# A change to a kernel

A Trainium2 kernel in raw Bass. Each change is traced through the code before it is run; then its result is given, and at the end why.

## The inputs

From the reference program:

~~~python
D_MODEL = 1024
BATCH = 1
SEQ = 128
DEPTH = 2
DEC_BATCH = 1
DEC_SEQ = 512
PAST_LEN = 128
GRID_W = 64
HEAD_DIM = 64
Q_BLOCK = 128
EPS = 1e-6
ROPE_THETA = 10000.0
MIX_WIDTH = D_MODEL
N_EVEN = (DEPTH + 1) // 2
N_ODD = DEPTH // 2
POOL_WINDOWS = (2, 4, 8, 16)
POOL_GROUPS = len(POOL_WINDOWS)
POOL_WIDTH = MIX_WIDTH // 4
POOL_GW = POOL_WIDTH // POOL_GROUPS
B_HEADS = (MIX_WIDTH - POOL_WIDTH) // HEAD_DIM
B_KV = B_HEADS // 3
EVEN_SIZES = (POOL_WIDTH, B_HEADS * HEAD_DIM, B_KV * HEAD_DIM, B_KV * HEAD_DIM)
C_HEADS = MIX_WIDTH // 2 // HEAD_DIM
C_KV = C_HEADS // 4
C_WINDOW = 128
D_HEADS = MIX_WIDTH // 2 // HEAD_DIM
NA_ROWS = 8
NA_COLS = 16
ODD_SIZES = (C_HEADS * HEAD_DIM, C_KV * HEAD_DIM, C_KV * HEAD_DIM,
             D_HEADS * HEAD_DIM, D_HEADS * HEAD_DIM, D_HEADS * HEAD_DIM)
D_FF = 2816
CONV_W = 3
kernel_name = 'hybrid_diffusion_prefix_trunk_step'
~~~

The reference program's inputs, by name, type and shape:

~~~text
x_prompt: float32 [1, 128, 1024]
x_sample: float32 [1, 512, 1024]
cache_b_k: float32 [1, 1, 128, 4, 64]
cache_b_v: float32 [1, 1, 128, 4, 64]
cache_c_k: float32 [1, 1, 128, 2, 64]
cache_c_v: float32 [1, 1, 128, 2, 64]
cache_d_k: float32 [1, 1, 128, 8, 64]
cache_d_v: float32 [1, 1, 128, 8, 64]
c: float32 [1, 1024]
c_ctx: float32 [1024]
w_mod: float32 [2, 1024, 6144]
b_mod: float32 [2, 6144]
g_mix_pre: float32 [2, 1024]
g_mix_post: float32 [2, 1024]
g_ffn_pre: float32 [2, 1024]
g_ffn_post: float32 [2, 1024]
w_in_even: float32 [1, 1024, 1536]
w_pool: float32 [1, 4, 64, 64]
pool_scale: float32 [1, 256]
g_q_b: float32 [1, 64]
g_k_b: float32 [1, 64]
w_in_odd: float32 [1, 1024, 2304]
sink_c: float32 [1, 8]
rpb_d: float32 [1, 8, 15, 31]
w_mix_out: float32 [2, 1024, 1024]
w_ffn_in: float32 [2, 1024, 5632]
w_ffn_conv: float32 [2, 3, 5632]
w_ffn_out: float32 [2, 2816, 1024]
~~~

## The kernel

This version passes the check below. Parts that the changes do not touch are left out, as marked.

~~~python
from contextlib import ExitStack
import concourse.bass as bass
from concourse import mybir
from concourse.alu_op_type import AluOpType as ALU
F32 = mybir.dt.float32
F32R = mybir.dt.float32r
ACT = mybir.ActivationFunctionType
AX = mybir.AxisListType
P = 128
D = 1024
KD = D // P
NS = 512
NP = 128
NT = NS + NP
HT = NT // 2
DH = 64
SCALE = DH ** -0.5
EPS = 1e-6
FH = 11
PAD = 8
AW = PAD + NS + 2 * PAD + NP + PAD
AP0 = PAD + NS + 2 * PAD
UW = 1 + NS + 2 + NP + 1
# ... lines 24 to 26 left out
SLOT = FH * P
CTX0, PR0 = NS, NS + NP
POOL_STEPS = 18
RPB = 15 * 64
UNITS = {}
NU = 0
for _l, _in in ((0, 12), (1, 18)):
    for _kind, _count in (("in", _in), ("mix", 8), ("fin0", 22), ("fout0", 8), ("fin1", 22), ("fout1", 8)):
        UNITS[(_l, _kind)] = (NU, _count)
        NU += _count
PHASES = list(UNITS)
# ... lines 38 to 40 left out
class Job:
    def __init__(self, kind, step):
# ... lines 43 to 52 left out
        self.kctx = PR0 if self.prompt else CTX0
        self.latent = 8 * self.pair + min(step % JOBS, 8)
# ... lines 55 to 68 left out
def kchunks(phase):
    return FH if phase[1].startswith("fout") else KD
def program(nc, a, o):
    with ExitStack() as ctx:
# ... lines 73 to 82 left out
        def sem(name):
            return ctx.enter_context(nc.semaphore(name))
# ... lines 85 to 87 left out
        whi = sb("whi", [P, 2, SLOT], F32R)
        wlo = sb("wlo", [P, 2, SLOT], F32R)
        region_h = place[0]
        hh = sb("hh", [P, KD, NT], F32R)
        hl = sb("hl", [P, KD, NT], F32R)
# ... lines 93 to 100 left out
        ident = sb("ident", [P, P])
        onesd = sb("onesd", [P, P])
        hsel = sb("hsel", [P, 8, 16])
        wpool = sb("wpool", [P, 2, P])
# ... lines 105 to 114 left out
        pscale = small[:, 0:2]
# ... lines 116 to 139 left out
        qk = over("qk", [P, 13, 6 * P])
        v = over("v", [P, 6, NT])
        assert pos[0] <= region_f + 2 * FH * NT * 4
        osb = y[:, :, :].rearrange("p k n -> p (k n)").rearrange("p (t d) -> p t d", t=5)
# ... lines 144 to 158 left out
        pfo = [work[:, i * AW:i * AW + NT] for i in range(2)]
        icnt = ring(4 * AW, 2, NT)
# ... lines 161 to 163 left out
        fsh, ft1, ft2 = (ring(1024 * i, 2, NS, yf) for i in range(3))
        fqn = ring(3072, 2, NS, yf)
        qkf = qk[:, :, :].rearrange("p k n -> p (k n)")
        fback = qkf[0:16, 6144:6144 + 8 * P]
        fstd = qkf[0:16, 7168:7168 + NT]
        frec = qkf[0:16, 7808:7808 + NT]
        ps = ctx.enter_context(nc.psum_tensor("ps", [P, 8, 512], F32))
        psf = ps[:, :, :].rearrange("p b n -> p (b n)")
        bankA = [ps[:, 0, 0:HT], ps[:, 2, 0:HT]]
# ... lines 173 to 178 stand in the diff
        s_raw = [sem("weights_loaded_0"), sem("weights_loaded_1")]
        s_hi = sem("weights_hi")
        s_lo = sem("weights_lo")
        s_unit = sem("unit_multiplied")
        s_fa = sem("first_half_read")
        s_fb = sem("second_half_read")
        s_const = sem("constants_loaded")
        s_ctx = sem("cached_context_loaded")
        s_ctx1 = sem("cached_context_1_loaded")
# ... lines 188 to 216 left out
        s_fn = sem("head_normed")
# ... lines 218 to 220 left out
        s_fro = sem("rope_done")
# ... lines 222 to 235 left out
        s_oe = sem("attention_out_ready")
        s_otp = sem("out_turned")
        s_pf = sem("pool_out_scaled")
        s_oth = sem("mix_in_hi")
        s_otl = sem("mix_in_lo")
# ... lines 241 to 252 left out
        def slot(t, s, k):
            return t[:, s, k * P:(k + 1) * P]
        CONSTS = [("cos", cos[:, :]), ("sin", sin[:, :]), ("maskc", maskc[:, :]), ("maskd", maskd[:, :]),
                  ("ident", ident[:, :]), ("onesd", onesd[:, :]), ("hsel", hsel[:, :, :]), ("fback", fback), ("wpool", wpool[:, :, :]), ("sel", sel[:, :]),
# ... lines 257 to 261 left out
        def part(t, k, f, n):
            return t[:, bass.ds(k, 1), f:f + n].rearrange("p a n -> p (a n)")
        def scores_of(job, s):
            if job.split:
                return ps[:, 2 * s:2 * s + 2, 0:HT]
            return psf[:, 1024 * s + job.lo:1024 * s + NT]
        def mod_col(layer, part, stream):
            c = 48 * layer + 8 * part
# ... lines 270 to 274 left out
        def _(sp):
# ... lines 276 to 284 left out
            with sp.Fori(1, 24) as it:
# ... lines 286 to 291 left out
            for kk, n in RUNS:
                src = w8 if kk == 8 else w11
                first = 1 if u == 0 else 0
                with sp.Fori(first, n // 2) as h:
                    for s in range(2):
                        sp.wait_ge(s_lo, 2 * h + (u + s - 1))
# ... lines 298 to 305 left out
        def _(act):
            def hi(s, kk, pair):
                act.wait_ge(s_raw[s], 16 * pair + 16)
                act.wait_ge(s_unit, 2 * pair + (s + 1))
                nc.scalar.activation(whi[:, s, 0:kk * P], raw[:, s, 0:kk * P], ACT.Copy).then_inc(s_hi, 1)
            def pairs(phase, evac, skip_first=0):
                u0, n = UNITS[phase]
                nxt = PHASES.index(phase) + 1
                kk = kchunks(phase)
                knext = kchunks(PHASES[nxt]) if nxt < len(PHASES) else None
                def body(h, k2):
                    for s in range(2):
                        act.wait_ge(s_unit, 2 * h + (u0 + s + 3))
                        if k2 is not None:
                            hi(s, k2, h + (u0 // 2 + 1))
                        evac(h, s, 2 * h + (u0 + s))
                return body, n // 2, kk, knext
            def run(phase, evac):
                body, n, kk, knext = pairs(phase, evac)
                if knext == kk:
                    with act.Fori(0, n) as h:
                        body(h, kk)
                else:
                    with act.Fori(0, n - 1) as h:
                        body(h, kk)
                    body(n - 1, knext)
            def copy_a(dst, s):
                nc.scalar.activation(dst, bankA[s], ACT.Copy).then_inc(s_fa, 1)
# ... lines 334 to 343 left out
            def pre_norm(layer, which):
                n = norm_index(layer, which)
                part = 0 if which == 0 else 3
                hidx = 8 * (2 * layer + which // 2)
                deviation(n)
                with act.Fori(0, KD // 2) as h:
                    for s in range(2):
                        act.wait_ge(s_t, 2 * h + (8 * n + s + 1))
                        act.wait_ge(s_hl, 2 * h + (hidx + s + 1))
                        for st, f, t in SEG:
                            last = nc.scalar.activation(
                                hf[s][:, f:t], tn[s][:, f:t], ACT.Identity,
                                scale=coef[:, layer, st, which, bass.ds(2 * h + s, 1)],
                                bias=mod_col(layer, part, st)[:, bass.ds(2 * h + s, 1)])
                        last.then_inc(s_tu, 1)
                        act.wait_ge(s_tu, 2 * h + (8 * n + s + 3))
                        nc.scalar.activation(chunk(hh, 2 * h + s), hf[s], ACT.Copy).then_inc(s_hh, 1)
            def post_norm(layer, which, squares):
                n = norm_index(layer, which)
                deviation(n)
                if squares:
                    with act.Fori(0, 4) as h:
# ... lines 366 to 370 left out
            act.dma_start(qk[:, 6:8, CTX0:PR0], a["kctx0"]).then_inc(s_ctx, 16)
# ... lines 372 to 375 left out
            nc.scalar.activation(cst[:, :, 0:2], csilu[:, :].rearrange("p (k s) -> p k s", s=2),
                                 ACT.Copy).then_inc(s_cst, 1)
            with act.Fori(0, 24) as b:
                for s in range(4):
                    act.wait_ge(s_mraw[s], 16 * b + 16)
                    act.wait_ge(s_mod, 4 * b + s + 1)
                    nc.scalar.activation(mh[:, s % 2, :], mraw[s], ACT.Copy).then_inc(s_mhi, 1)
# ... lines 383 to 386 left out
            with act.Fori(0, 4) as h:
# ... lines 388 to 391 left out
            def unit_pair(pair, dsts, k2=KD):
                for s in range(2):
                    act.wait_ge(s_unit, 2 * pair + (s + 3))
                    hi(s, k2, pair + 1)
                    copy_a(dsts[s], s)
            def value_pair(pair, col):
                act.wait_ge(s_unit, 2 * pair + 4)
                for s in range(2):
                    hi(s, KD, pair + 1)
                nc.scalar.activation(v[:, 0:2, bass.ds(col, 2 * P)], ps[:, 0, :], ACT.Copy).then_inc(s_fa, 2)
            act.wait_ge(s_azero, 1)
            unit_pair(0, [apad[s][:, PAD:PAD + HT] for s in range(2)])
            with act.Fori(0, 4) as h:
                unit_pair(h + 1, [part(qk, 2 * h + s, 0, HT) for s in range(2)])
                for s in range(2):
                    act.wait_ge(s_fa, 2 * h + s + 5)
                    act.wait_ge(s_fb, 2 * h + s + 5)
                    act.nop(nofuse=True)
                    for f, src, n in ((0, 0, NS), (NS, PR0, NP)):
                        nc.scalar.activation(part(y, 2 * h + s, f, n), part(qk, 2 * h + s, src, n),
# ... lines 412 to 415 left out
            value_pair(5, 0)
            def attention(kind):
                g0, its, _ = GROUPS[kind]
                nj, jb = 2 * JOBS, JOBS * g0
                with act.Fori(0, its) as it:
                    for step in range(nj + 1):
                        if step < nj:
# ... lines 423 to 437 left out
                            nc.scalar.activation(dst, src, ACT.Exp, bias=stat8[:, 1, s:s + 1],
                                                 scale=sc, accum_out=stat8[:, 3, s:s + 1]).then_inc(s_p, 1)
                        if step >= 1:
                            job = Job(kind, step - 1)
                            jv = nj * it + (jb + step - 1)
                            if not job.prompt:
                                act.wait_ge(s_pt, jv + 3)
                                act.wait_ge(s_o, jv + 1)
                                nc.scalar.activation(pts[:, (step - 1) % 2, job.lo:NS], ps[:, 4, job.lo:NS],
                                                     ACT.Copy).then_inc(s_pta, 1)
            attention("B")
            def mix_in_hi(n, first_event, dst0, wait_pool=False):
                for c in range(n):
# ... lines 451 to 462 stand in the diff
            def y_phase(phase, norm, copies, squares):
                u0, n = UNITS[phase]
                def f(h, s, u):
                    if copies:
                        copy_a(part(y, 2 * h + s, 0, HT), s)
                    if squares:
                        act.wait_ge(s_fa, u + 3)
                        act.wait_ge(s_fb, u + 3)
                        square(2 * h + s, norm, chunk(y, 2 * h + s), s)
                run(phase, f)
            def ffn_half(layer, half):
                phase = (layer, f"fin{half}")
                u0 = UNITS[phase][0]
                f0 = 22 * layer + FH * half
                def f(h, s, u):
# ... lines 478 to 480 left out
                    act.wait_ge(s_fa, u + 3)
                    act.wait_ge(s_fb, u + 3)
# ... lines 483 to 485 left out
                    nc.scalar.activation(cb[s], ub[s][:, 1:1 + CW], ACT.Copy,
                                         scale=wconv[:, bass.ds(2 * h + (2 * f0 + s), 1), 1]).then_inc(s_c1, 1)
                    if s == 1:
# ... lines 489 to 491 left out
                        nc.scalar.activation(ffh[:, bass.ds(h, 1), :].rearrange("p a n -> p (a n)"), fft,
                                             ACT.Copy).then_inc(s_ffh, 1)
                run(phase, f)
# ... lines 495 to 501 left out
            y_phase((0, "mix"), 1, True, True)
# ... lines 503 to 507 left out
            p1 = UNITS[(1, "in")][0] // 2
            with act.Fori(0, 6) as h:
                unit_pair(h + p1, [part(qk, 2 * h + s, 0, HT) for s in range(2)])
            act.wait_ge(s_unit, 2 * p1 + 12 + 3)
            hi(0, KD, p1 + 7)
            copy_a(qk[:, 12, 0:HT], 0)
            act.wait_ge(s_unit, 2 * p1 + 13 + 3)
            hi(1, KD, p1 + 7)
            nc.scalar.activation(v[:, 0:4, 0:P], latent[1], ACT.Copy).then_inc(s_fa, 1)
            with act.Fori(0, 2) as h:
                value_pair(h + (p1 + 7), 256 * h + P)
# ... lines 519 to 521 left out
            y_phase((1, "mix"), 5, True, True)
# ... lines 523 to 527 left out
        def _(dve):
            V = nc.vector
            def lo(s, kk, u):
                dve.wait_ge(s_hi, u + 1)
                V.tensor_tensor(wlo[:, s, 0:kk * P], raw[:, s, 0:kk * P], whi[:, s, 0:kk * P].bitcast(F32),
                                ALU.subtract).then_inc(s_lo, 1)
            def run(phase, evac):
                u0, n = UNITS[phase]
                nxt = PHASES.index(phase) + 1
                kk = kchunks(phase)
                knext = kchunks(PHASES[nxt]) if nxt < len(PHASES) else None
                def body(h, k2):
                    for s in range(2):
                        u = 2 * h + (u0 + s)
                        dve.wait_ge(s_unit, u + 3)
                        evac(h, s, u, lambda: lo(s, k2, u + 2) if k2 is not None else None)
                if knext == kk:
                    with dve.Fori(0, n // 2) as h:
                        body(h, kk)
                else:
                    with dve.Fori(0, n // 2 - 1) as h:
                        body(h, kk)
                    body(n // 2 - 1, knext)
            def copy_b(dsts, s):
                f = 0
                for dst in dsts:
                    n = HT if len(dsts) == 1 else (NS - HT, NP)[f > 0]
                    last = V.tensor_copy(dst, bankB[s][:, f:f + n])
                    f += n
                last.then_inc(s_fb, 1)
            def unit_pair(pair, dsts, k2=KD):
                for s in range(2):
                    dve.wait_ge(s_unit, 2 * pair + (s + 3))
                    copy_b(dsts[s], s)
                    lo(s, k2, 2 * pair + (s + 2))
# ... lines 563 to 567 left out
            def pre_norm(layer, which):
# ... lines 569 to 571 left out
                with dve.Fori(0, KD // 2) as h:
                    for s in range(2):
                        dve.wait_ge(s_hh, 2 * h + (hidx + s + 1))
                        V.tensor_tensor(chunk(hl, 2 * h + s), hf[s], chunk(hh, 2 * h + s).bitcast(F32),
                                        ALU.subtract).then_inc(s_hl, 1)
            def post_norm(layer, which):
                n = norm_index(layer, which)
                reciprocal(n)
                with dve.Fori(0, KD // 2) as h:
                    for s in range(2):
                        dve.wait_ge(s_t, 2 * h + (8 * n + s + 1))
                        for st, f, t in SEG:
                            xs = part(x, 2 * h + s, f, t - f)
                            last = V.scalar_tensor_tensor(
                                out=xs, in0=tn[s][:, f:t], scalar=coef[:, layer, st, which, bass.ds(2 * h + s, 1)],
                                in1=xs, op0=ALU.mult, op1=ALU.add)
                        last.then_inc(s_tu, 1)
# ... lines 589 to 591 left out
            def mod_rows(n, b):
                dve.wait_ge(s_mod, 4 * n + 6)
                dve.wait_ge(s_mt, n + 1)
                V.tensor_copy(mrow[b], ps[0:4, 5 + b, :]).then_inc(s_mrow, 1)
            def mod_blocks(h, first=False):
                for b in range(2):
                    for s in range(4):
# ... lines 599 to 601 left out
                        if s == 1 and not (first and b == 0):
                            mod_rows(2 * h + (b - 1), 1 - b)
            mod_blocks(0, True)
            with dve.Fori(1, 12) as h:
# ... lines 606 to 611 left out
            for st in range(2):
                V.tensor_tensor(mod[:, st, :], ps[:, 4, 0:192].rearrange("p (c s) -> p s c", s=2)[:, st, :], bmod[:, :],
                                ALU.add).then_inc(s_modb, 1)
            dve.wait_ge(s_modb, 2)
            for layer in range(2):
                for st in range(2):
                    for w in range(4):
                        m = mod_col(layer, (1, 2, 4, 5)[w], st)
                        V.scalar_tensor_tensor(out=coef[:, layer, st, w, :], in0=m, scalar=1.0 if w % 2 == 0 else 0.0,
                                               in1=gains[:, layer, w, :], op0=ALU.add, op1=ALU.mult).then_inc(s_coef, 1)
            pre_norm(0, 0)
            def value_pair(pair, col):
                dve.wait_ge(s_unit, 2 * pair + 4)
                V.tensor_copy(v[:, 2:4, bass.ds(col, 2 * P)], ps[:, 1, :].rearrange("p (t n) -> p t n", t=2))
                V.tensor_copy(v[:, 5, bass.ds(col, 2 * P)], ps[:, 2, 0:2 * P]).then_inc(s_fb, 2)
                for s in range(2):
                    lo(s, KD, 2 * pair + (s + 2))
            dve.wait_ge(s_azero, 1)
            unit_pair(0, [(apad[s][:, PAD + HT:PAD + NS], apad[s][:, AP0:AP0 + NP]) for s in range(2)])
            with dve.Fori(0, 4) as h:
                unit_pair(h + 1, [(part(qk, 2 * h + s, HT, NS - HT), part(qk, 2 * h + s, PR0, NP)) for s in range(2)])
            dve.wait_ge(s_fstd, 2)
            V.reciprocal(frec, fstd).then_inc(s_frec, 1)
            value_pair(5, 0)
            def head_norm(c, g, s):
                dve.wait_ge(s_frb, c + 1)
                dve.wait_ge(s_fro, c + 1)
                for f, n, rec_ in ((0, HT, hrecA[s]), (HT, NS - HT, hrecB[s][:, 0:NS - HT])):
                    last = V.scalar_tensor_tensor(out=fqn[s][:, f:f + n], in0=part(qk, c, f, n), scalar=g, in1=rec_,
                                                  op0=ALU.mult, op1=ALU.mult)
                last.then_inc(s_fn, 1)
                pr = part(qk, c, PR0, NP)
                V.scalar_tensor_tensor(out=pr, in0=pr, scalar=g, in1=hrecB[s][:, NS - HT:HT], op0=ALU.mult,
                                       op1=ALU.mult).then_inc(s_fn, 1)
            def rope_products(r, s):
                dve.wait_ge(s_fro, r + 1)
                dve.wait_ge(s_fn, 2 * r + 2)
                dve.nop(nofuse=True)
                V.stream_shuffle(fsh[s], fqn[s], [i ^ 1 for i in range(32)]).then_inc(s_fsh, 1)
                V.tensor_tensor(ft2[s], fqn[s], cos[:, :], ALU.mult).then_inc(s_ft2, 1)
            def rope_sum(c, r, s):
                dve.wait_ge(s_ft1, r + 1)
                dve.wait_ge(s_ft2, r + 1)
                V.tensor_tensor(part(qk, c, 0, NS), ft1[s], ft2[s], ALU.add).then_inc(s_fro, 1)
            def rope_pair(h, r0, norm):
                for s in range(2):
                    norm(2 * h + s, 2 * h + (r0 + s), s)
                    rope_products(2 * h + (r0 + s), s)
                for s in range(2):
                    rope_sum(2 * h + s, 2 * h + (r0 + s), s)
            with dve.Fori(0, 3) as h:
                rope_pair(h, 0, lambda c, r, s: head_norm(c, gqk[:, 0:1], s))
            rope_pair(3, 0, lambda c, r, s: head_norm(c, gqk[:, 1:2], s))
            def scale_values(job, jv, it, t):
                dve.wait_ge(s_o, jv)
                dve.wait_ge(s_rinv, jv)
                V.tensor_scalar(osb[:, job.t, bass.ds(job.head_col(it), DH)], ps[:, 6 + t, 0:DH],
                                stat8[:, 5, t:t + 1], None, ALU.mult).then_inc(s_oe, 1)
            def attention(kind):
                g0, its, _ = GROUPS[kind]
                nj, jb = 2 * JOBS, JOBS * g0
                with dve.Fori(0, its) as it:
                    for step in range(nj + 3):
                        now, last, old = (Job(kind, i) if 0 <= i < nj else None for i in (step, step - 1, step - 3))
# ... lines 676 to 679 left out
                        if now:
# ... lines 681 to 683 left out
                            if now.scaled:
# ... lines 685 to 691 left out
                                else:
                                    if not now.prompt:
# ... lines 694 to 696 left out
                                        for b, f, n in ((0, 0, HT), (1, HT, NS - HT)):
                                            V.scalar_tensor_tensor(out=sbuf[:, f:f + n], in0=ps[:, 2 * s + b, 0:n],
                                                                   scalar=SCALE, in1=erow[e][:, r0 + f:r0 + f + n],
                                                                   op0=ALU.mult, op1=ALU.add)
                                        scores = ps[:, 2 * s + 1, NS - HT:HT]
# ... lines 702 to 710 left out
                        if last and kind == "C":
# ... lines 712 to 725 left out
                        if last:
                            if kind == "C":
                                dve.wait_ge(s_den, nj * it + step)
                                sums = stat8[:, 4, t:t + 1]
                            dve.wait_ge(s_p, jv + 2)
                            dve.wait_ge(s_oe, jv)
                            V.reciprocal(stat8[:, 5, t:t + 1], sums).then_inc(s_rinv, 1)
                            dve.wait_ge(s_pt, jv + 2)
                            dve.wait_ge(s_o, jv)
                            V.tensor_copy(pts[:, t, NS:NT], ps[:, 5, 0:NP]).then_inc(s_ptb, 1)
            attention("B")
            def mix_in_lo(n, oth0, dst0):
# ... lines 738 to 746 stand in the diff
                V.tensor_tensor(hl[:, c, :], pfo[c], hh[:, c, :].bitcast(F32), ALU.subtract).then_inc(s_otl, 1)
            mix_in_lo(6, 2, 2)
            def y_phase(phase, add):
                u0, n = UNITS[phase]
                if add:
                    dve.wait_ge(s_fa, u0 + 2)
                    dve.wait_ge(s_fb, u0 + 2)
                def f(h, s, u, split):
                    if add:
                        ya = part(y, 2 * h + s, 0, HT)
                        yb = part(y, 2 * h + s, HT, HT)
                        V.tensor_tensor(ya, bankA[s], ya, ALU.add).then_inc(s_fa, 1)
                        V.tensor_tensor(yb, bankB[s], yb, ALU.add).then_inc(s_fb, 1)
                    else:
                        copy_b([part(y, 2 * h + s, HT, HT)], s)
                    split()
                run(phase, f)
            def ffn_half(layer, half):
                f0 = 22 * layer + FH * half
                def f(h, s, u, split):
# ... lines 767 to 769 left out
                    copy_b([ub[s][:, 1 + HT:1 + NS], ub[s][:, UP0:UP0 + NP]], s)
# ... lines 771 to 792 left out
                dve.wait_ge(s_out, 32 * (layer + 1))
                ffn_half(layer, 0)
                y_phase((layer, "fout0"), False)
                ffn_half(layer, 1)
                y_phase((layer, "fout1"), True)
            y_phase((0, "mix"), False)
            post_norm(0, 1)
            pre_norm(0, 2)
            ffn(0)
# ... lines 802 to 828 stand in the diff
            y_phase((1, "mix"), False)
            post_norm(1, 1)
            pre_norm(1, 2)
            ffn(1)
            post_norm(1, 3)
        @block.gpsimd
        def _(pool):
            G = nc.gpsimd
            def scale_rows(n, src):
                pool.wait_ge(s_rec, n + 1)
                with pool.Fori(0, KD // 2) as h:
# ... lines 840 to 842 left out
            def rope_sin(pairs, r0):
                with pool.Fori(0, pairs) as h:
# ... lines 845 to 847 left out
            def clear_q(n):
                for q in (qh, ql):
                    G.memset(q[DH:P, :, 0, :].bitcast(F32), 0.0).then_inc(s_qzero, 1)
                    G.memset(q[0:DH, :, 1, :].bitcast(F32), 0.0).then_inc(s_qzero, 1)
                pool.wait_ge(s_qzero, 4 * n)
            def stage_k(slot_, chunk_, before):
                G.tensor_copy(kh[:, slot_, :], chunk(qk, chunk_)).then_inc(s_stage, 1)
                pool.wait_ge(s_stage, before + 1)
                G.tensor_tensor(kl[:, slot_, :], chunk(qk, chunk_), kh[:, slot_, :].bitcast(F32),
                                ALU.subtract).then_inc(s_stage, 1)
            def stage(kind, it, i):
# ... lines 859 to 868 left out
                pieces = [(slice(DH * half, DH * half + DH), half, f, src, w)
                          for half in range(2) for f, src, w in ((0, 0, NS), (NS, PR0, NP))]
                for rows, half, f, src, w in pieces:
                    G.tensor_copy(qh[rows, i, half, f:f + w], qk[rows, bass.ds(qc, 1), src:src + w].rearrange(
# ... lines 873 to 875 left out
                for rows, half, f, src, w in pieces:
                    G.tensor_tensor(ql[rows, i, half, f:f + w], qk[rows, bass.ds(qc, 1), src:src + w].rearrange(
# ... lines 878 to 882 left out
            for c in range(2):
                pool.dma_start(icnt[c], a["icnt"][c]).then_inc(s_icnt, 16)
# ... lines 885 to 890 left out
            for c in range(2):
                pool.wait_ge(s_fa, c + 3)
                pool.wait_ge(s_fb, c + 3)
# ... lines 894 to 902 left out
                for f, src, n in ((0, PAD, NS), (NS, AP0, NP)):
                    for rows, t in ((slice(0, 64), t0), (slice(64, P), t1)):
                        step(G.tensor_tensor(icnt[c][rows, f:f + n], t[rows, src:src + n], icnt[c][rows, f:f + n],
                                             ALU.mult))
                    step(G.tensor_tensor(icnt[c][:, f:f + n], icnt[c][:, f:f + n], apad[c][:, src:src + n],
                                         ALU.subtract))
            assert steps[0] == POOL_STEPS
            pool.wait_ge(s_unit, 12 + 2)
            clear_q(1)
            rope_sin(4, 0)
            pool.wait_ge(s_fro, 8 + 2)
            pool.wait_ge(s_fn, 16)
            pool.wait_ge(s_fa, 12 + 2)
            pool.wait_ge(s_fb, 12 + 2)
            pool.wait_ge(s_ctx, 32)
            pool.dma_start(o["k0"], qk[:, 6:8, PR0:PR0 + NP]).then_inc(s_out, 16)
# ... lines 919 to 922 left out
            with pool.Fori(0, 3) as it:
# ... lines 924 to 930 left out
            pool.wait_ge(s_unit, UNITS[(1, "in")][0] + 2)
            pool.dma_start(qk[:, 8:13, CTX0:PR0], a["kctx1"]).then_inc(s_ctx1, 16)
            pool.dma_start(v[:, 4, :], a["vctx1"]).then_inc(s_ctx1, 16)
            pool.wait_ge(s_hl, 24 + 2)
            def load_bias(e, head):
                pool.dma_start(erow[e], a["rpb"][head]).then_inc(s_eload[e], 16)
            def mask_bias(e, n):
                pool.wait_ge(s_eload[e], 16 * n)
                r = erow[e].rearrange("p (r c) -> p r c", c=64)
# ... lines 940 to 950 stand in the diff
            pool.wait_ge(s_fb, u1 + 2)
            pool.wait_ge(s_ctx1, 32)
            pool.dma_start(o["k1"], qk[:, 8:13, PR0:PR0 + NP]).then_inc(s_out, 16)
            pool.dma_start(o["v1"], v[:, 5, :]).then_inc(s_out, 16)
            pool.wait_ge(s_sc, JOBS * 6 + 30)
            stage_k(0, 12, 52)
            pool.wait_ge(s_stage, 54)
            with pool.Fori(0, 2) as it:
                for i in range(2):
# ... lines 960 to 978 left out
        def _(pe):
            T = nc.tensor
            for s, credit in ((s_unit, 2), (s_fa, 2), (s_fb, 2), (s_mod, 2), (s_mt, 2), (s_stat, 2), (s_tu, 2), (s_hl, 2),
                              (s_fro, 2), (s_sc, 30), (s_ss, 2), (s_p, 2), (s_pt, 2),
                              (s_pta, 1), (s_ptb, 1), (s_o, 2), (s_rinv, 2), (s_oe, 2), (s_cv, 2), (s_sg, 1),
                              (s_ffm, 1), (s_ffl, 1)):
                pe.sem_inc(s, credit)
            def unit(s, u, kk, hi, lo):
                pe.wait_ge(s_lo, u + 1)
                pe.wait_ge(s_fa, u + 1)
                pe.wait_ge(s_fb, u + 1)
                for k in range(kk):
                    for n, (w, h) in enumerate(((whi, hi), (whi, lo), (wlo, hi))):
                        st, sp_ = k == 0 and n == 0, k == kk - 1 and n == 2
                        T.matmul(bankA[s], slot(w, s, k), h[:, k, 0:HT], start=st, stop=sp_)
                        last = T.matmul(bankB[s], slot(w, s, k), h[:, k, HT:NT], start=st, stop=sp_)
                last.then_inc(s_unit, 1)
            def first_down(u, f0):
                pe.wait_ge(s_lo, u + 1)
                pe.wait_ge(s_fa, u + 1)
                pe.wait_ge(s_fb, u + 1)
                for k in range(FH):
                    pe.wait_ge(s_ffl, f0 + k + 2)
                    for n, (w, h) in enumerate(((whi, ffh), (whi, ffl), (wlo, ffh))):
                        st, sp_ = k == 0 and n == 0, k == FH - 1 and n == 2
                        T.matmul(bankA[0], slot(w, 0, k), h[:, k, 0:HT], start=st, stop=sp_)
                        last = T.matmul(bankB[0], slot(w, 0, k), h[:, k, HT:NT], start=st, stop=sp_)
                last.then_inc(s_unit, 1)
            def unit_v(s, u):
                pe.wait_ge(s_lo, u + 1)
                pe.wait_ge(s_fa, u + 1)
                pe.wait_ge(s_fb, u + 1)
                for t in range(5):
                    out = latent[s][:, t * P:(t + 1) * P] if t < 4 else context[s]
                    for k in range(KD):
                        for n, (w, h) in enumerate(((whi, hh), (whi, hl), (wlo, hh))):
                            last = T.matmul(out, h[:, k, t * P:(t + 1) * P], slot(w, s, k),
                                            start=k == 0 and n == 0, stop=k == KD - 1 and n == 2)
                last.then_inc(s_unit, 1)
            def pair_v(u):
                pe.wait_ge(s_lo, u + 2)
                pe.wait_ge(s_fa, u + 2)
                pe.wait_ge(s_fb, u + 2)
                for t in range(5):
                    out = ps[:, t // 2, t % 2 * 2 * P:(t % 2 + 1) * 2 * P].rearrange("p (a n) -> p a n", a=2)
                    for k in range(KD):
                        for n, (w, h) in enumerate(((whi, hh), (whi, hl), (wlo, hh))):
                            last = T.matmul(out, h[:, k, t * P:(t + 1) * P], w[:, :, k * P:(k + 1) * P],
                                            start=k == 0 and n == 0, stop=k == KD - 1 and n == 2)
                last.then_inc(s_unit, 2)
            def dense(s, u):
                unit(s, u, KD, hh, hl)
            def stat(n, k, s):
                first, last = (k == 0, k == KD - 1) if isinstance(k, int) else (False, False)
                if first and n:
                    pe.wait_ge(s_std, 2 * n)
                pe.wait_ge(s_sq, k + (8 * n + 1))
                T.matmul(statA, onesd[:, :], sq[s][:, 0:HT], start=first, stop=last)
                T.matmul(statB, onesd[:, :], sq[s][:, HT:NT], start=first, stop=last).then_inc(s_stat, 1)
            pe.wait_ge(s_cst, 2)
            pe.wait_ge(s_const, 16 * n_const)
            def mod_turn(n, b):
                pe.wait_ge(s_mrow, n + 1)
                for j in range(4):
                    last = T.matmul(ps[:, 4, bass.ds(8 * n + 2 * j, 2)], mrow[b][:, j * P:(j + 1) * P],
                                    sel[:, :], start=True, stop=True)
                last.then_inc(s_mt, 1)
            def mod_blocks(h, first=False):
                for b in range(2):
                    for s in range(4):
                        pe.wait_ge(s_mlo, 8 * h + (4 * b + s + 1))
                        for kk in range(2):
                            k = 2 * s + kk
                            T.matmul(ps[0:4, 5 + b, :], cst[:, k, :], mh[:, s % 2, kk * 512:(kk + 1) * 512],
                                     start=k == 0, stop=False)
                            last = T.matmul(ps[0:4, 5 + b, :], cst[:, k, :], ml[:, s % 2, kk * 512:(kk + 1) * 512],
                                            start=False, stop=k == KD - 1)
                        last.then_inc(s_mod, 1)
                        if s == 2 and not (first and b == 0):
                            mod_turn(2 * h + (b - 1), 1 - b)
            mod_blocks(0, True)
            with pe.Fori(1, 12) as h:
                mod_blocks(h)
            mod_turn(23, 1)
            for k in range(KD):
                stat(0, k, k % 2)
            def dense_pairs(u0, n):
# ... lines 1066 to 1084 stand in the diff
            for c in range(8):
                T.matmul(statA[0:16], hsel[:, c, :], y[:, c, 0:HT], start=c == 0, stop=c == 7)
                last = T.matmul(statB[0:16], hsel[:, c, :], y[:, c, HT:NT], start=c == 0, stop=c == 7)
            last.then_inc(s_fst, 1)
            pair_v(10)
            pe.wait_ge(s_frec, 1)
            for c in range(8):
                if c >= 2:
                    pe.wait_ge(s_fn, 2 * (c - 1))
                s = c % 2
                T.matmul(hrecA[s], fback[:, c * P:(c + 1) * P], frec[:, 0:HT], start=True, stop=True)
                T.matmul(hrecB[s], fback[:, c * P:(c + 1) * P], frec[:, HT:NT], start=True, stop=True).then_inc(s_frb, 1)
            def attention(kind):
# ... lines 1098 to 1101 left out
                with pe.Fori(0, its) as it:
                    for step in range(-ahead, nj + 1):
                        if step + ahead < nj:
# ... lines 1105 to 1114 left out
                            if job.split:
                                runs = [(ps[:, 2 * s, 0:HT], 0, HT), (ps[:, 2 * s + 1, 0:HT], HT, HT)]
# ... lines 1117 to 1121 left out
                            for n, (q, k) in enumerate(((qh, kh), (qh, kl), (ql, kh))):
                                for out, k0, w in runs:
                                    last = T.matmul(out, q[:, job.pair, job.half, job.q0:job.q0 + P],
                                                    k[:, kslot, k0:k0 + w], start=n == 0, stop=n == 2)
                            last.then_inc(s_sc, 1)
                        if 0 <= step < nj:
# ... lines 1128 to 1132 left out
                            if not job.prompt:
                                pe.wait_ge(s_pta, 16 * it + (8 * g0 + job.latent + 1))
                                for c in range(job.lo, NS, P):
                                    T.transpose(ps[:, 4, c:c + P], pb[step % 4][:, c:c + P], ident[:, :])
                            T.transpose(ps[:, 5, 0:P], pb[step % 4][:, NS:NT], ident[:, :]).then_inc(s_pt, 1)
                        if step >= 1:
                            job = Job(kind, step - 1)
                            s = (step - 1) % 2
                            jv = nj * it + (jb + step - 1)
                            pe.wait_ge(s_ptb, jv + 2)
                            if not job.prompt:
                                pe.wait_ge(s_pta, 16 * it + (8 * g0 + job.latent + 2))
                            pe.wait_ge(s_oe, jv + 1)
                            keys = [(job.lo + P * i, t) for i, t in enumerate(job.tiles)] + [(NS, job.vctx)]
                            for i, (c, t) in enumerate(keys):
                                last = T.matmul(ps[:, 6 + s, 0:DH], pts[:, s, c:c + P],
                                                v[:, t, bass.ds(job.v_col(it), DH)], start=i == 0,
# ... lines 1150 to 1171 stand in the diff
                    if phase[1] == "mix":
# ... lines 1173 to 1183 stand in the diff
                    stat(n, 2 * h - 1, 1)
                    one(h, 1)
                    stat(n, 2 * h, 0)
                one(3, 0)
                stat(n, 5, 1)
                one(3, 1)
                stat(n, 6, 0)
                stat(n, 7, 1)
            def ffn(layer):
                for half in range(2):
                    u0 = UNITS[(layer, f"fin{half}")][0]
                    if half == 0:
                        first_pair(u0, 8 * (2 * layer + 1))
                        dense_pairs(u0 + 2, FH - 1)
                    else:
                        dense_pairs(u0, FH)
                    f0 = 22 * layer + FH * half
                    if half == 0:
                        u0, n = UNITS[(layer, "fout0")]
                        first_down(u0, f0)
                        unit(1, u0 + 1, FH, ffh, ffl)
                        with pe.Fori(1, n // 2) as h:
                            for s in range(2):
                                unit(s, 2 * h + (u0 + s), FH, ffh, ffl)
                    else:
                        y_units((layer, "fout1"), norm_index(layer, 3))
# ... lines 1210 to 1216 stand in the diff
            stats(4)
            u1 = UNITS[(1, "in")][0]
            first_pair(u1, 16)
            dense_pairs(u1 + 2, 5)
            dense(0, u1 + 12)
            unit_v(1, u1 + 13)
            with pe.Fori(0, 2) as h:
                pair_v(2 * h + (u1 + 14))
            pe.wait_ge(s_p, 60 + 2)
# ... lines 1226 to 1233 stand in the diff
def kernel(x_prompt, x_sample, cache_b_k, cache_b_v, cache_c_k, cache_c_v, cache_d_k, cache_d_v,
           c, c_ctx, w_mod, b_mod, g_mix_pre, g_mix_post, g_ffn_pre, g_ffn_post,
           w_in_even, w_pool, pool_scale, g_q_b, g_k_b, w_in_odd, sink_c, rpb_d,
           w_mix_out, w_ffn_in, w_ffn_conv, w_ffn_out):
    import numpy as np
    import concourse.bacc as bacc
    from concourse.bass_utils import run_bass_kernel_spmd as run
    (x_prompt, x_sample, cache_b_k, cache_b_v, cache_c_k, cache_c_v, cache_d_k, cache_d_v, c, c_ctx, w_mod, b_mod,
     g_mix_pre, g_mix_post, g_ffn_pre, g_ffn_post, w_in_even, w_pool, pool_scale, g_q_b, g_k_b, w_in_odd, sink_c,
# ... lines 1243 to 1249 left out
    def feature_major(t):
        return t.T.reshape(-1, P, t.shape[0]).transpose(1, 0, 2)
    def cols(vec):
        return vec.reshape(-1, P).T
# ... lines 1254 to 1275 left out
    cos_t = np.cos(ang)[:, feat].T
    sin_t = np.sin(ang)[:, feat].T * np.where(np.arange(P) % 2 == 0, -1.0, 1.0)[:, None]
    low = -1e30
    i, j = np.arange(P)[:, None], np.arange(P)[None, :]
    before, after, zero = np.where(j >= i, 0.0, low), np.where(j <= i, 0.0, low), np.zeros((P, P))
# ... lines 1281 to 1285 left out
    for g, win in enumerate((2, 4, 8, 16)):
        for f, n in ((0, NS), (NS, NP)):
# ... lines 1288 to 1308 left out
    odd_k = np.concatenate([cache_d_k[0, 0].reshape(NP, 512), cache_c_k[0, 0].reshape(NP, 128)], axis=1)
    odd_v = np.concatenate([cache_c_v[0, 0].reshape(NP, 128), cache_d_v[0, 0].reshape(NP, 512)], axis=1)
    arrays = {
# ... lines 1312 to 1317 left out
        "gains": gains_in, "small": small_in, "wpool": wp, "wconv": np.concatenate(conv, axis=1),
        "kctx0": feature_major(cache_b_k[0, 0].reshape(NP, 256)), "vctx0": cache_b_v[0, 0].reshape(NP, 256),
        "kctx1": feature_major(odd_k), "vctx1": odd_v, "rpb": rpb_rows,
        "cos": cos_t, "sin": sin_t, "maskc": maskc_t, "maskd": maskd_t, "icnt": counts, "ident": np.eye(P),
# ... lines 1322 to 1324 left out
    shapes = {"x": (P, KD * NT), "k0": (P, 2, NP), "v0": (P, 256), "k1": (P, 5, NP), "v1": (P, NT)}
# ... lines 1326 to 1335 left out
    return (xo[NS:][None], xo[:NS][None],
            k0.reshape(1, 1, NP, 4, DH), v0.reshape(1, 1, NP, 4, DH),
            k1[:, 512:].reshape(1, 1, NP, 2, DH), v1[:, :128].reshape(1, 1, NP, 2, DH),
            k1[:, :512].reshape(1, 1, NP, 8, DH), v1[:, 128:].reshape(1, 1, NP, 8, DH))
~~~

## The check

Each version is built for the chip and then run in the instruction-level simulator with its race detector on. The run must end, and the outputs must be finite and agree with the reference within bounds. A version can fail by a data race, a semaphore race, a deadlock, NaN or inf, wrong values, a read of memory that it has not written, or a refusal by the build. The simulator fills memory that was never written with NaN and refuses most reads of bytes that still belong to an earlier tile. The race detector takes semaphore waits and drains, with what follows from them, as order. Queue order serves between TensorE's matmuls and transposes, except in the row-tile case below; on another engine it does not order a compute instruction's write after an earlier compute instruction's read, whatever the distance. It also counts as data races, when nothing orders them, two engines on one PSUM bank and 32-partition quadrant, reads included; two matmuls from different row tiles of one tiling mode into one bank and quadrant; and two Pool instructions in which different Q7 cores both read or both write the same 16 partitions, the cores being counted from each operand's start partition. A wait on an engine's compute instruction covers its earlier compute instructions. Most reads of SBUF or PSUM bytes last written under another tensor's name are refused, padding included.

## Change 1, to the kernel above

~~~diff
--- before.py
+++ after.py
@@ -173,6 +173,8 @@
         bankB = [ps[:, 1, 0:HT], ps[:, 3, 0:HT]]
         latent = [ps[:, 0, :], ps[:, 2, :]]
         context = [ps[:, 1, 0:NP], ps[:, 3, 0:NP]]
+        turned = [ps[:, 4, :], ps[:, 6, :]]
+        turned_ctx = [ps[:, 5, 0:NP], ps[:, 7, 0:NP]]
         statA, statB = ps[:, 5, 0:HT], ps[:, 6, 0:HT]
         hrecA = [ps[:, 5, 0:HT], ps[:, 3, 0:HT]]
         hrecB = [ps[:, 6, 0:HT], ps[:, 4, 0:HT]]
@@ -451,12 +453,12 @@
                     e = first_event + c
                     s = c % 2
                     act.wait_ge(s_otp, e + 1)
-                    nc.scalar.activation(hh[:, dst0 + c, 0:NS], latent[s], ACT.Copy).then_inc(s_oth, 1)
-                    nc.scalar.activation(hh[:, dst0 + c, NS:NT], context[s], ACT.Copy).then_inc(s_oth, 1)
+                    nc.scalar.activation(hh[:, dst0 + c, 0:NS], turned[s], ACT.Copy).then_inc(s_oth, 1)
+                    nc.scalar.activation(hh[:, dst0 + c, NS:NT], turned_ctx[s], ACT.Copy).then_inc(s_oth, 1)
             for c in range(2):
                 act.wait_ge(s_otp, c + 1)
-                nc.scalar.activation(pfo[c][:, 0:NS], latent[c], ACT.Copy, scale=pscale[:, c:c + 1]).then_inc(s_pf, 1)
-                nc.scalar.activation(pfo[c][:, NS:NT], context[c], ACT.Copy, scale=pscale[:, c:c + 1]).then_inc(s_pf, 1)
+                nc.scalar.activation(pfo[c][:, 0:NS], turned[c], ACT.Copy, scale=pscale[:, c:c + 1]).then_inc(s_pf, 1)
+                nc.scalar.activation(pfo[c][:, NS:NT], turned_ctx[c], ACT.Copy, scale=pscale[:, c:c + 1]).then_inc(s_pf, 1)
                 act.wait_ge(s_pf, 2 * c + 2)
                 nc.scalar.activation(hh[:, c, :], pfo[c], ACT.Copy).then_inc(s_oth, 1)
             mix_in_hi(6, 2, 2)
@@ -738,9 +740,9 @@
                 for c in range(n):
                     s = c % 2
                     dve.wait_ge(s_oth, oth0 + 2 * c + 2)
-                    V.tensor_tensor(hl[:, dst0 + c, 0:NS], latent[s], hh[:, dst0 + c, 0:NS].bitcast(F32),
+                    V.tensor_tensor(hl[:, dst0 + c, 0:NS], turned[s], hh[:, dst0 + c, 0:NS].bitcast(F32),
                                     ALU.subtract).then_inc(s_otl, 1)
-                    V.tensor_tensor(hl[:, dst0 + c, NS:NT], context[s], hh[:, dst0 + c, NS:NT].bitcast(F32),
+                    V.tensor_tensor(hl[:, dst0 + c, NS:NT], turned_ctx[s], hh[:, dst0 + c, NS:NT].bitcast(F32),
                                     ALU.subtract).then_inc(s_otl, 1)
             for c in range(2):
                 dve.wait_ge(s_oth, c + 1)
@@ -802,27 +804,30 @@
             post_norm(0, 3)
             pre_norm(1, 0)
             p1 = UNITS[(1, "in")][0] // 2
-            with dve.Fori(0, 6) as h:
-                unit_pair(h + p1, [(part(qk, 2 * h + s, HT, NS - HT), part(qk, 2 * h + s, PR0, NP)) for s in range(2)])
+            def take_plain(c, r, s):
+                dve.wait_ge(s_fa, c + (2 * p1 + 3))
+                dve.wait_ge(s_fb, c + (2 * p1 + 3))
+                dve.wait_ge(s_fro, r + 1)
+                V.tensor_copy(fqn[s], part(qk, c, 0, NS)).then_inc(s_fn, 2)
+            def qk_pair(h, first):
+                unit_pair(h + (p1 + first // 2), [(part(qk, 2 * h + (first + s), HT, NS - HT),
+                                                   part(qk, 2 * h + (first + s), PR0, NP)) for s in range(2)])
+            with dve.Fori(0, 2) as h:
+                qk_pair(h, 0)
+                rope_pair(h, 8, take_plain)
+            with dve.Fori(0, 4) as h:
+                qk_pair(h, 4)
             dve.wait_ge(s_unit, 2 * p1 + 12 + 3)
             copy_b((qk[:, 12, HT:NS], qk[:, 12, PR0:PR0 + NP]), 0)
             lo(0, KD, 2 * p1 + 14)
             dve.wait_ge(s_unit, 2 * p1 + 13 + 3)
             V.tensor_copy(v[:, 5, 0:P], context[1]).then_inc(s_fb, 1)
             lo(1, KD, 2 * p1 + 15)
-            with dve.Fori(0, 2) as h:
-                value_pair(h + (p1 + 7), 256 * h + P)
-            u1 = UNITS[(1, "mix")][0]
-            dve.wait_ge(s_fa, u1 + 2)
-            dve.wait_ge(s_fb, u1 + 2)
-            def take_plain(c, r, s):
-                dve.wait_ge(s_fro, r + 1)
-                V.tensor_copy(fqn[s], part(qk, c, 0, NS)).then_inc(s_fn, 2)
-            with dve.Fori(0, 2) as h:
-                rope_pair(h, 8, take_plain)
             take_plain(12, 12, 0)
             rope_products(12, 0)
             rope_sum(12, 12, 0)
+            with dve.Fori(0, 2) as h:
+                value_pair(h + (p1 + 7), 256 * h + P)
             attention("C")
             attention("D")
             mix_in_lo(8, 14, 0)
@@ -940,11 +945,11 @@
                 G.tensor_tensor(r, r, maskd[:, :].unsqueeze(1).to_broadcast([P, 15, 64]), ALU.add).then_inc(s_e, 1)
             for e in range(4):
                 load_bias(e, e)
-            pool.wait_ge(s_unit, UNITS[(1, "mix")][0] + 2)
-            clear_q(2)
             rope_sin(2, 8)
             pool.wait_ge(s_fsh, 13)
             G.tensor_tensor(ft1[0], fsh[0], sin[:, :], ALU.mult).then_inc(s_ft1, 1)
+            pool.wait_ge(s_unit, UNITS[(1, "mix")][0] + 2)
+            clear_q(2)
             u1 = UNITS[(1, "mix")][0]
             pool.wait_ge(s_fro, 13 + 2)
             pool.wait_ge(s_fa, u1 + 2)
@@ -1066,19 +1071,21 @@
                 with pe.Fori(0, n) as h:
                     for s in range(2):
                         dense(s, 2 * h + (u0 + s))
+            def pair_chunk(k):
+                for s in range(2):
+                    for n, (w, h) in enumerate(((whi, hh), (whi, hl), (wlo, hh))):
+                        st, sp_ = k == 0 and n == 0, k == KD - 1 and n == 2
+                        T.matmul(bankA[s], slot(w, s, k), h[:, k, 0:HT], start=st, stop=sp_)
+                        last = T.matmul(bankB[s], slot(w, s, k), h[:, k, HT:NT], start=st, stop=sp_)
+                    if k == KD - 1:
+                        last.then_inc(s_unit, 1)
             def first_pair(u0, hl0):
                 pe.wait_ge(s_lo, u0 + 2)
                 pe.wait_ge(s_fa, u0 + 2)
                 pe.wait_ge(s_fb, u0 + 2)
                 for k in range(KD):
                     pe.wait_ge(s_hl, hl0 + k + 3)
-                    for s in range(2):
-                        for n, (w, h) in enumerate(((whi, hh), (whi, hl), (wlo, hh))):
-                            st, sp_ = k == 0 and n == 0, k == KD - 1 and n == 2
-                            T.matmul(bankA[s], slot(w, s, k), h[:, k, 0:HT], start=st, stop=sp_)
-                            last = T.matmul(bankB[s], slot(w, s, k), h[:, k, HT:NT], start=st, stop=sp_)
-                        if k == KD - 1:
-                            last.then_inc(s_unit, 1)
+                    pair_chunk(k)
             first_pair(0, 0)
             dense_pairs(2, 4)
             pe.wait_ge(s_fsq, 2 * 8)
@@ -1150,22 +1157,31 @@
                                                 stop=i == len(keys) - 1)
                             last.then_inc(s_o, 1)
             attention("B")
-            def turn(n, e0, otl0, chunk0):
-                for c in range(n):
+            def turn(n, otl0, u0, ready):
+                for c in range(n + 2):
                     s = c % 2
-                    if c >= 2:
+                    if 2 <= c < n:
                         pe.wait_ge(s_otl, otl0 + 2 * (c - 1) + 2)
-                    for t in range(5):
-                        out = latent[s][:, t * P:(t + 1) * P] if t < 4 else context[s]
-                        last = T.transpose(out, osb[:, t, c * P:(c + 1) * P], ident[:, :])
-                    last.then_inc(s_otp, 1)
+                    if c < n:
+                        for t in range(5):
+                            out = turned[s][:, t * P:(t + 1) * P] if t < 4 else turned_ctx[s]
+                            last = T.transpose(out, osb[:, t, c * P:(c + 1) * P], ident[:, :])
+                        last.then_inc(s_otp, 1)
+                    k = c + KD - n - 2
+                    if k == 0:
+                        pe.wait_ge(s_lo, u0 + 2)
+                        pe.wait_ge(s_fa, u0 + 2)
+                        pe.wait_ge(s_fb, u0 + 2)
+                    if k >= 0:
+                        pe.wait_ge(s_otl, ready(k))
+                        pair_chunk(k)
             pe.wait_ge(s_pool, POOL_STEPS)
+            pe.wait_ge(s_oe, 60 + 2)
             for c in range(2):
-                T.matmul(latent[c], wpool[:, c, :], icnt[c][:, 0:NS], start=True, stop=True)
-                T.matmul(context[c], wpool[:, c, :], icnt[c][:, NS:NT], start=True, stop=True).then_inc(s_otp, 1)
-            pe.wait_ge(s_oe, 60 + 2)
+                T.matmul(turned[c], wpool[:, c, :], icnt[c][:, 0:NS], start=True, stop=True)
+                T.matmul(turned_ctx[c], wpool[:, c, :], icnt[c][:, NS:NT], start=True, stop=True).then_inc(s_otp, 1)
             pe.wait_ge(s_pf, 4)
-            turn(6, 2, 0 + 2, 2)
+            turn(6, 2, UNITS[(0, "mix")][0], lambda k: 3 + k if k < 2 else 2 + 2 * k)
             def y_units(phase, n):
                 u0, _ = UNITS[phase]
                 def one(h, s):
@@ -1173,11 +1189,9 @@
                         dense(s, 2 * h + (u0 + s))
                     else:
                         unit(s, 2 * h + (u0 + s), FH, ffh, ffl)
-                if phase[1] == "mix":
-                    one(0, 0)
-                else:
+                if phase[1] != "mix":
                     first_down(u0, 22 * phase[0] + FH)
-                one(0, 1)
+                    one(0, 1)
                 stat(n, 0, 0)
                 with pe.Fori(1, 3) as h:
                     one(h, 0)
@@ -1210,7 +1224,6 @@
             def stats(n):
                 for k in range(KD):
                     stat(n, k, k % 2)
-            pe.wait_ge(s_otl, 14 + 2 - 2)
             y_units((0, "mix"), 1)
             stats(2)
             ffn(0)
@@ -1226,8 +1239,7 @@
             attention("C")
             attention("D")
             pe.wait_ge(s_oe, 140 + 2)
-            turn(8, 8, 14, 0)
-            pe.wait_ge(s_otl, 30)
+            turn(8, 14, UNITS[(1, "mix")][0], lambda k: 14 + 2 * (k + 1) + 2)
             y_units((1, "mix"), 5)
             stats(6)
             ffn(1)
~~~

### Trace

1. The hunks in order.
 - New names `turned` (banks 4 and 6) and `turned_ctx` (banks 5 and 7, 128 columns).
 - ACT `mix_in_hi` and the pool-out copies read `turned` instead of `latent`/`context`.
 - DVE `mix_in_lo` does the same.
 - DVE layer 1: RoPE for chunks 0-3 moves inside the unit loop, chunk 12 moves before the value pairs, and `take_plain` gains `s_fa`/`s_fb` waits.
 - Pool: `clear_q(2)` and its `s_unit` wait move after `rope_sin(2, 8)`.
 - PE: `pair_chunk` is factored out. `turn` interleaves the first mix pair. The `s_oe` wait moves before the pool matmuls.
 - PE: `y_units` drops units 0 and 1 for mix. The waits on `s_otl` 14 and 30 go.

2. Semaphore bases. Layer 0 units: in 0-11, mix 12-19, fin0 20-41, fout0 42-49, fin1 50-71, fout1 72-79. Layer 1: in 80-97, mix from 98. So p1=40. PE pre-credits `s_unit`, `s_fa`, `s_fb` and `s_fro` by 2.

3. PSUM in the turn. Does the `turned` set clash with attention? Attention uses banks 0-3 for scores, 4 and 5 for transposes, 6 and 7 for outputs. Bank 4 is read by ACT (`s_pta`), bank 5 by DVE (`s_ptb`), 6 and 7 by DVE (`s_oe`). The last PE output matmul waited `s_ptb >= jv+2` with jv=59, which is 61. The credit is 1 and 60 jobs give 61, so bank 5 is drained. `s_pta` is waited likewise for latent jobs; the last jobs may be prompt jobs, but the last latent job's own output matmul waited for its copy. `s_oe >= 62` is 60 evacuations plus credit 2, all. The move of that wait ahead of the pool matmuls covers banks 6 and 7. For "D", `s_oe >= 142` covers 140.

4. Pool matmuls. c=0 writes banks 4 and 5, c=1 writes banks 6 and 7. ACT reads bank 4 at `s_otp >= 1`, while PE writes 6 and 7. Then `s_pf >= 4` precedes `turn`. c=0 transposes into 4/5 after all pf copies. DVE's pool part reads `pfo`, in SBUF. Closed.

5. `turn(6, 2, 12, ...)`. c=0: writes 4/5, otp 3. k=0+8-6-2=0, so it waits `s_lo >= 14`, `s_fa >= 14`, `s_fb >= 14`, then `s_otl >= ready(0)=3`. The old code treated the pool lo's as otl 1 and 2; `otl0`=2 and the old final wait was 14 = 2+12. So `s_otl` has no credit, and chunk 0 needs 1 and chunk 1 needs 2. `ready(0)=3`, `ready(1)=4`: these demand one and two increments from c=0's hl (chunk 2), which were produced after otp 3. At k=0, c=0 has been transposed and otp incremented; ACT copies chunk 2 and DVE subtracts, giving 3 and 4. It progresses. c=1: k=1, ready 4. c=2: waits otl >= 2+2+2=6? The formula `otl0 + 2*(c-1)+2` at c=2 gives 2+2+2=6, which covers c=0 and c=1, and c=1 was transposed, so this is reachable. k=2: ready(2)=6, chunk 2 needs 4. c=3: wait 8, k=3 ready 8 (needs 6). c=5: wait 2+8+2=12; k=5 ready 12, needs 10. c=6: k=6, ready 14, total 14. c=7: k=7, ready(7)=16. The total of increments is what matters: 2 from the pool part plus 12 from `mix_in_lo(6,...)` make 14.

6. Does anything lift `s_otl` to 16? Old turn at c=2 waited for 6. With otl0=2 and no credit, c=2 reuses slot 0 and needs only 4, so 6 is one chunk more; that leaves doubt about the pool part's count. The loop over c in range(2) on DVE waits `s_oth >= c+1` and increments once at the printed `V.tensor_tensor(hl[:, c, :], pfo[c], ...)`. The old wait is `14 + 2 - 2` = 14. For the last chunk, `ready(7)` = 2+2*7 = 16. The lambda is `3 + k if k < 2 else 2 + 2 * k`. The credit list in the PE prologue holds no `s_otl`. Layer 1 ready: `14 + 2*(k+1) + 2` at k=7 is 32, whereas the old wait was 30 = 14+16.

7. Resolve the ambiguity of the last value. Old: `pe.wait_ge(s_otl, 14 + 2 - 2)` and `pe.wait_ge(s_otl, 30)` passed. Could 16 be reached before PE needs it? `mix_in_lo(8, 14, 0)` follows attention("C") and ("D"), which need PE to run on past unit 13. Layer 0's increments are two in the c loop and 2 per c of 6: 14. The kernel above prints all of `mix_in_lo`: two `.then_inc(s_otl, 1)` per trip, then `for c in range(2):` with one wait and the one subtract. ACT matches: `mix_in_hi(6, 2, 2)` starts at otp event 2, and `s_oth` 2 for the pool part.

8. Could left-out lines increment `s_otl`? Old turn at c=3 waited 8, with c=0..2 giving 2+6=8. Old c=2 waited 6 with c=0,1 giving 2+4=6: exact production with no surplus needed. A surplus of 2 would also pass there. In layer 1, the old turn with otl0=14 at c=7 waited 14+12+2=28, with seven chunks giving 28; the final wait was 30. A hidden extra of two would make the old waits too weak: c=2's wait of 6 would still cover c=0 (2+2+2=6). So the printed waits alone do not exclude a surplus. `s_otl` is "mix_in_lo", and the credit loop `pe.sem_inc` is printed in full without it. A hidden increment elsewhere is not supported by any printed line; the lines between are printed in the diff's context.

9. The hunk context once more: `mix_in_lo` lines 738-746 are all in the diff, and line 747 is the subtract. Per trip two increments, six trips, two singles. The total before layer 1 is 14, so PE stops at c=7, k=7 on `s_otl >= 16`. DVE then waits in `y_phase((0, "mix"), False)` for `s_unit` u+3=15, which needs unit 12 to end. ACT waits there too. PE never increments it.

10. Remaining places. Layer 1 in: `take_plain` c=0 waits `s_fa >= 83`: credit 2 plus units 0-80 is 83, right. `fqn` reuse is held by `s_fro >= r+1`. Chunk 12: 95 = 2+93, right. The ring buffers `fsh`, `ft1`, `ft2` lie over `y`, whose layer 0 use ended with post_norm(0,3). Pool's `rope_sin` before `clear_q` sits on other buffers, as printed. Layer 1 turn: at k=7, ready is 32 against 14+16=30, the same excess of 2.

11. Check the excess at earlier k in layer 1: `turn(8, ...)` has c=0 with k=-2, c=2 with k=0 and ready 18. Chunks 0 and 1 give 18, and c=2 was transposed; this passes. c=8, k=6: ready 30, all eight chunks give 30. c=9, k=7: 32, never reached. Both calls show the same off-by-one-chunk at the last k.

12. Forecast. The finding met first is the layer 0 wait for 16 where the printed increments end at 14, with ACT and DVE both waiting on `s_unit`. It holds on every schedule. The RoPE move and bank changes close. The forecast is a hang.

Verdict before the run: it deadlocks (chance of passing: 5 in 100).

### Result

The version deadlocked.

~~~text
DeadlockException: Deadlock detected!
simulate(): machine quiescent with 29 timeline(s) still parked — deadlock:
  core 0 I-12838: parked on SemWait { wait: SyncWait { sync_type: semaphore, id: 103, ant_name: Some("weights_lo"), wait_mode: sem_ge_reg, wait_value: None, wait_reg: Some("SP_tmp_151") }, receive_overhead_ns: 0 }
  core 0 I-12884: parked on SemWait { wait: SyncWait { sync_type: semaphore, id: 104, ant_name: Some("unit_multiplied"), wait_mode: sem_ge_reg, wait_value: None, wait_reg: Some("Activation_tmp_886") }, receive_overhead_ns: 4 }
  core 0 I-13024: parked on SemWait { wait: SyncWait { sync_type: semaphore, id: 104, ant_name: Some("unit_multiplied"), wait_mode: sem_ge_reg, wait_value: None, wait_reg: Some("DVE_tmp_3544") }, receive_overhead_ns: 11 }
  core 0 I-6484: parked on SemWait { wait: SyncWait { sync_type: semaphore, id: 130, ant_name: Some("reciprocal_ready"), wait_mode: sem_ge_imm, wait_value: Some(2), wait_reg: None }, receive_overhead_ns: 8 }
  core 0 I-8188: parked on SemWait { wait: SyncWait { sync_type: semaphore, id: 165, ant_name: Some("mix_in_lo"), wait_mode: sem_ge_imm, wait_value: Some(16), wait_reg: None }, receive_overhead_ns: 29 }
[cut]
~~~

## Trying a fix

Steps 9 to 11 found this: `I-8188` is PE parked on "mix_in_lo" at immediate 16, `ready(7)` in layer 0, against 14 increments. Both lambdas add 2 for a credit `s_otl` never gets. They must give chunk k's own count, 14 and 30 at the end.

~~~diff
--- before.py
+++ after.py
@@ -1182,5 +1182,5 @@
                 T.matmul(turned_ctx[c], wpool[:, c, :], icnt[c][:, NS:NT], start=True, stop=True).then_inc(s_otp, 1)
             pe.wait_ge(s_pf, 4)
-            turn(6, 2, UNITS[(0, "mix")][0], lambda k: 3 + k if k < 2 else 2 + 2 * k)
+            turn(6, 2, UNITS[(0, "mix")][0], lambda k: 1 + k if k < 2 else 2 * k)
             def y_units(phase, n):
                 u0, _ = UNITS[phase]
@@ -1240,5 +1240,5 @@
             attention("D")
             pe.wait_ge(s_oe, 140 + 2)
-            turn(8, 14, UNITS[(1, "mix")][0], lambda k: 14 + 2 * (k + 1) + 2)
+            turn(8, 14, UNITS[(1, "mix")][0], lambda k: 14 + 2 * (k + 1))
             y_units((1, "mix"), 5)
             stats(6)
~~~

Layer 0 now asks for 1, 2, 4 up to 14, and layer 1 for 16 up to 30, exactly when chunk k's `hl` is written. The last wait also covers every read of banks 4 to 7 before `stat` writes 5 and 6. The hang hid layer 1, so the moved RoPE, whose rings and `erow` lie partly in left-out lines, is the remaining risk. Chance of passing: 80 in 100.

The patched version passed the check.

The run confirms both lambdas: layer 0 ends at 14 and layer 1, which the hang had hidden, at 30, with the moved RoPE in place; no run tested the layer 1 line alone, and the patched version was not run on a chip. It cures the fault and gives up no part of the change. The wait `otl0 + 2 * (c - 1) + 2`, older than the change, still asks for one chunk more than reuse of slot `c % 2` needs.

## Why change 1 failed

The deciding rule is in the code: a wait for more than the increments that can precede it add up to, credits included, never ends. Before the change, PE asked for the totals themselves, `14 + 2 - 2` and 30, in front of the mix units, so each could be reached. A chip would hang too: the Trainium skill's page on debugging hangs lists unsatisfiable semaphore waits as a cause.

The trace in hindsight. Steps 5 and 9 decided it, and the trace named the right wait before the run.

Step 8 stops short where it concludes that "the printed waits alone do not exclude a surplus": the waits together with the earlier version's pass do. With a surplus of two in layer 0, the old `turn` wait of 6 would still cover c=0, since 2 + 2 + 2 = 6. The final wait of 30 in layer 1 would then pass one chunk before the last `hl` is written, and the version before the change passes the check, race detector included. The failing run settles that step's doubt for layer 0: no hidden increment lifted the count to 16.

Step 10's "sits on other buffers, as printed" rests on left-out lines, since neither the placement of `qh` and `ql` nor the body of `rope_sin` is printed. The patched version keeps that reordering and passes, race detector included. The layer 1 excess in steps 6 and 11 recounts correctly, 32 against 30, and the patched version does not have it.

To carry over. When a final wait is replaced by per-chunk waits from a formula, evaluate the formula at each chunk, the last included, and compare it with the increments that can come before that wait, credits included. Here the first seven values were reachable and only the last exceeded the total.
